# A change to a kernel

A Trainium2 kernel in raw Bass. Each change is traced through the code before it is run; then its result is given, and at the end why.

## The inputs

From the reference program:

~~~python
D_MODEL = 1024
BATCH = 1
SEQ = 512
DEPTH = 2
PLE_DIM = 256
N_EVEN = (DEPTH + 1) // 2
N_ODD = DEPTH // 2
A_WIDTH = D_MODEL // 2
A_GROUPS = 4
A_GROUP_DIM = A_WIDTH // A_GROUPS
A_CHUNK = 128
B_HEADS = 4
B_HEAD_DIM = (D_MODEL // 2) // B_HEADS
B_WIDTH = B_HEADS * B_HEAD_DIM
B_CONV = 4
B_CHUNK = 64
C_HEADS = 8
C_HEAD_DIM = D_MODEL // (2 * C_HEADS)
C_VALUE_DIM = 2 * C_HEAD_DIM
Q_BLOCK = 128
D_FF = 4 * D_MODEL
EVEN_IN = 2 * A_WIDTH + 4 * B_WIDTH + 2 * B_HEADS
NORM_EPS = 1e-6
RES_SCALE = 0.5
CHUNK = 64
CONV_DIM = D_MODEL // 2
CONV_WIDTH = 3
HG_HEADS = 4
HG_DK = 128
HG_DV = (D_MODEL // 2) // HG_HEADS
HG_FDIM = HG_HEADS * HG_DK
HG_WIDTH = HG_HEADS * HG_DV
SB_HEADS = 16
SB_HEAD_DIM = D_MODEL // SB_HEADS
SB_WIDTH = SB_HEADS * SB_HEAD_DIM
D_FF_2 = 4 * D_MODEL
N_EVEN_2 = (DEPTH + 1) // 2
N_ODD_2 = DEPTH // 2
AB_IN = 3 * CONV_DIM + 2 * HG_FDIM + 2 * HG_WIDTH
AB_MIX = CONV_DIM + HG_WIDTH
EPS = 1e-6
_drawn_inputs = setup_inputs
def setup_inputs(seed=0):
    out = dict(first_inputs(seed))
    for name, value in second_inputs(seed + 1).items():
        if name != "x":
            out[name + "_2"] = value
    return out
def setup_inputs(seed=0):
    import zlib
    import numpy as np
    out = dict(_drawn_inputs(seed))
    spreads = {}
    factors = {'gmlp_v_gain': 3.249,
     'attn_q_gain': 2.854,
     'attn_k_gain': 3.046,
     'ln_ple': 4.688,
     'norm_mix_2': 6.713,
     'norm_mlp_2': 46.01,
     'hg_norm_2': 200.0,
     'lb_logits_2': 8.0,
     'q_norm_2': 200.0,
     'k_norm_2': 200.0,
     'w_qkv_2': 8.0,
     'w_out_c_2': 8.0}
    for name, (base, spread) in spreads.items():
        noise = np.random.default_rng([zlib.crc32(name.encode()), seed]).standard_normal(out[name].shape)
        drawn = base * np.exp(spread * noise) if base else spread * noise
        out[name] = __import__('jax').numpy.asarray(drawn.astype(out[name].dtype))
    for name, factor in factors.items():
        out[name] = (out[name] * factor).astype(out[name].dtype)
    return out
~~~

## The kernel

This version passes the check below. Parts that the changes do not touch are left out, as marked.

~~~python
import math
from contextlib import ExitStack
import concourse.bass as bass
from concourse import mybir
F32 = mybir.dt.float32
F32R = mybir.dt.float32r
I32 = mybir.dt.int32
U32 = mybir.dt.uint32
ALU = mybir.AluOpType
ACT = mybir.ActivationFunctionType
AX_X = mybir.AxisListType.X
P = 128
T = 512
NT = T // P
D = 1024
ND = D // P
# ... lines 17 to 22 left out
class Steps:
    def __init__(self, sem, names, first=0):
        self.sem, self.names, self.n, self.first = sem, list(names), 0, first
        assert len(set(self.names)) == len(self.names)
    def __call__(self, name):
        assert self.names[self.n % len(self.names)] == name, (self.names[self.n % len(self.names)], name)
        self.n += 1
        return self.sem, 1
    def at(self, unit, name):
        return self.sem, (unit - self.first) * len(self.names) + self.names.index(name) + 1
    def before(self, unit):
        return self.sem, unit * len(self.names)
def vector_rows():
    rows, at = [], 0
# ... lines 37 to 49 left out
def program(nc: bass.Bass, dram, out, upto="end"):
    rows, col, n_tables = vector_rows()
    ctx = ExitStack()
    with ctx:
        def sb(name, shape, dt=F32):
            return ctx.enter_context(nc.sbuf_tensor(name, shape, dt))
        def sem(name):
            return ctx.enter_context(nc.semaphore(name))
# ... lines 58 to 62 left out
        w_raw = sb("w_raw", [P, 4, ND, P])
        w_hi = sb("w_hi", [P, 4, ND, P], F32R)
        w_lo = sb("w_lo", [P, 4, ND, P], F32R)
# ... lines 66 to 68 left out
        ident = sb("ident", [P, P])
        ones = sb("ones", [P, P])
# ... lines 71 to 74 left out
        ident_r = sb("ident_r", [P, P], F32R)
# ... lines 76 to 80 left out
        small = sb("small", [P, 96])
# ... lines 82 to 86 left out
        ps = [ctx.enter_context(nc.psum_tensor(f"ps{i}", [P, T], F32)) for i in range(2)]
        pair = [ctx.enter_context(nc.psum_tensor(f"pair{i}", [P, 2, T], F32)) for i in range(3)]
        ps += [pair[i // 2][:, i % 2, :] for i in range(6)]
        w_load = [sem(f"w_load{s}") for s in range(4)]
        w_cut_hi = sem("w_cut_hi")
        w_ready = sem("w_ready")
        mm_done = sem("mm_done")
        bank_free = [sem(f"bank_free{j}") for j in range(4)]
        phase_end = {e: sem(f"phase_end_{e}") for e in ("pe", "act", "dve")}
        def loaded(q, j):
            return w_load[j], 16 * q + 16
        def ready(q, j):
            return w_ready, 4 * q + j + 1
        def done(q, j):
            return mm_done, 4 * q + j + 1
        def freed(q, j):
            return bank_free[j], q + 1
# ... lines 104 to 116 left out
        quads, n_quads = {}, 0
# ... lines 118 to 140 left out
        out_sent = sem("out_sent")
# ... lines 142 to 164 left out
        def blocks(a):
            return a.rearrange("p (b t) -> p b t", t=P)
        def over_blocks(mask):
            return mask.unsqueeze(1).to_broadcast([P, NT, P])
# ... lines 169 to 224 left out
        def weight_chunk(sp, q, j, src):
            if not (isinstance(q, int) and q == 0):
                sp.wait_ge(*ready(q - 1, j))
            sp.dma_start(w_raw[:, j, :, :], src.rearrange("(k p) n -> p k n", p=P)).then_inc(w_load[j], 16)
        def half_chunk(sp, q, j, src):
            sp.wait_ge(*ready(q - 1, j))
            sp.dma_start(w_raw[:, j, :, :].rearrange("p (k n) c -> p k (n c)", n=2),
                         src.rearrange("(k p) m -> p k m", p=P)).then_inc(w_load[j], 16)
# ... lines 233 to 263 left out
        def mlp_stream(sp, i, quarter):
            w1, w2 = mlp_w[i]
            for n in range(16):
# ... lines 267 to 269 left out
                else:
                    weight_chunk(sp, q, n % 4, w2[bass.ds(quarter * 1024, 1024), (n - 8) * P:(n - 7) * P])
        def with_ada(i, quarter):
            return i < 2 and quarter is not LAST_QUARTER
# ... lines 274 to 276 left out
            return range(8 + 8 * (n - 8) // 6, 8 + 8 * (n - 7) // 6) if n < 14 else range(0)
        def ada_load_one(queue, layer, quarter, m):
            part, k = divmod(m, ND)
            queue.wait_ge(ada_read, 16 * quarter + (48 * layer + m + 1))
            src = dram["ada_w_2"][layer][k * P:(k + 1) * P, bass.ds(quarter * 2 * D + part * D, D)]
            queue.dma_start(ada_w[:, m % 4, :], src).then_inc(ada_load[m % 4], 16)
# ... lines 283 to 288 stand in the diff
        def cut_hi(q, j):
            for k in HALVES:
                last = nc.gpsimd.tensor_scalar(w_hi[:, j, k, :], w_raw[:, j, k, :], 1.0, 1.0, ALU.mult, ALU.mult)
            last.then_inc(w_cut_hi, 1)
        def cut_lo(pool, q, j):
            pool.wait_ge(w_cut_hi, 4 * q + j + 1)
            for k in QUARTERS:
                last = nc.gpsimd.tensor_tensor(w_lo[:, j, k, :], w_raw[:, j, k, :], w_hi[:, j, k, :].bitcast(F32),
                                               ALU.subtract)
            last.then_inc(w_ready, 1)
        def slot_free():
            nc.gpsimd.tensor_tensor(slot_mark[:, 0:1], slot_mark[:, 1:2], slot_mark[:, 1:2], ALU.subtract)
# ... lines 301 to 307 stand in the diff
            with pool.Fori(1, n_quads) as q:
                for j in range(4):
                    pool.wait_ge(*loaded(q, j))
                    pool.wait_ge(*done(q - 1, j))
                    slot_free()
                    cut_hi(q, j)
                    cut_lo(pool, q, j)
        def dense(pe, q, j, hi, lo, rhs_ready=None, ks=range(ND), wide=False, apart=None):
            if ks[0] == 0:
# ... lines 317 to 319 left out
                elif j >= 2 and not wide:
                    pe.wait_ge(bank_free[j - 2], q + 1)
                elif not (isinstance(q, int) and q == 0):
                    if j < 2:
                        pe.wait_ge(bank_free[j + 2], q)
                    if wide:
                        pe.wait_ge(bank_free[j], q)
# ... lines 327 to 335 left out
        def dense_pair(pe, first, second, hi, lo, rhs_ready, wide=False, within=None, ahead=None, lag=3):
# ... lines 337 to 346 left out
        consts_ready = sem("consts_ready")
# ... lines 348 to 350 left out
        y_half = [sem("y_half0"), sem("y_half1")]
        y_turned, first_hi, first_lo = sem("y_turned"), sem("first_hi"), sem("first_lo")
# ... lines 353 to 362 left out
        def small_loads():
# ... lines 364 to 370 left out
            loads.append((lam_in[:, :, :], dram["diff_lambda"].to_broadcast([P, 4, 64])))
            loads.append((gates_b[:, 0:4], dram["gdn_a_log"].to_broadcast([P, 4])))
            loads.append((gates_b[:, 4:8], dram["gdn_dt_bias"].to_broadcast([P, 4])))
            loads.append((gmlp_ws[:, :, :], dram["gmlp_ws"][0].rearrange("g t s -> t g s")))
            loads.append((gmlp_bs[:, :, :], dram["gmlp_bs"].to_broadcast([P, 4, P])))
            loads.append((gates_w[:, :, :], dram["w_in_e"][0].rearrange("(k p) n -> p k n", p=P)[:, :, 3072:3080]))
            return loads
        BY_ACT = 11
        def load_small(queue, some):
            with nc.allow_non_contiguous_dma(reason="eight columns of w_in_e"):
                for dst, src in some:
                    queue.dma_start(dst, src).then_inc(small_load, 16)
# ... lines 383 to 393 stand in the diff
        rows_in_table = [max(at + n - t * P for _, at, n in rows if at // P == t) for t in range(n_tables)]
        n_small = 16 * (len(rows) + 4 + 6 - 1)
        def setup_gpsimd():
            nc.gpsimd.iota(idx[:, :], [[1, P]], base=0, channel_multiplier=-1,
                           allow_small_or_imprecise_dtypes=True).then_inc(iota_done, 1)
            nc.gpsimd.iota(s_idx, [[0, P]], base=0, channel_multiplier=1).then_inc(iota_done, 1)
            nc.gpsimd.iota(t_idx, [[1, P]], base=0, channel_multiplier=0).then_inc(iota_done, 1)
# ... lines 401 to 408 stand in the diff
                nc.scalar.activation(tt[:, 0:2, :].rearrange("p a t -> p (a t)"), x_in[:, b, :], ACT.Square,
                                     accum_out=squares_sum[:, b:b + 1]).then_inc(*token("sq"))
                act.wait_ge(*token.at(b, "sq"))
                nc.scalar.activation(token_ln[:, b:b + 1], squares_sum[:, b:b + 1], ACT.Ln, scale=1.0 / D, bias=eps_col
                                     ).then_inc(*token("ln"))
# ... lines 414 to 419 stand in the diff
                nc.scalar.activation(x_hi[:, k, :], ps[2 + k % 4][:, :], ACT.Identity, scale=vt[:, k:k + 1]
                                     ).then_inc(first_hi, 1)
        def small_exps(act):
            act.wait_ge(for_act, 1)
            nc.scalar.activation(small[:, 40:42], small[:, 38:40], ACT.Exp).then_inc(acted, 1)
# ... lines 425 to 442 stand in the diff
                r = rows_in_table[t]
                last = nc.tensor.transpose(ps[4][:, t * P:t * P + r], table_in[0:r, t, :], ident[0:r, 0:r])
            last.then_inc(table_turned, 1)
            for g in range(4):
                last = nc.tensor.transpose(ps[5][:, g * P:(g + 1) * P], gmlp_ws[:, g, :], ident[:, :])
            last.then_inc(ws_turned, 1)
        def raw_turn(pe, r):
            b, half = divmod(r, 2)
            if r:
                pe.wait_ge(raw_copied, r)
            for n in range(4):
                last = nc.tensor.transpose(ps[7][:, n * P:(n + 1) * P], x_in[:, b, (4 * half + n) * P:(4 * half + n + 1) * P],
                                           ident[:, :])
            last.then_inc(raw_turned, 1)
        def raw_copy(v, r):
            b, half = divmod(r, 2)
            v.wait_ge(raw_turned, r + 1)
            nc.vector.tensor_copy(h[:, 4 * half:4 * half + 4, b * P:(b + 1) * P], blocks(ps[7][:, :])).then_inc(raw_copied, 1)
        def ada_sum(pe, layer, quarter, part):
            pe.wait_ge(ada_summed, 2 * quarter + (6 * layer + part + 1))
# ... lines 463 to 466 left out
        def ada_product(v, layer, quarter, m):
            part, k = divmod(m, ND)
            acc, w = ada_acc[:, part, :], ada_w[:, m % 4, :]
            v.wait_ge(ada_load[m % 4], 64 * quarter + (192 * layer + 16 * (m // 4 + 1)))
            if k:
                v.wait_ge(ada_read, 16 * quarter + (4 + 48 * layer + m))
                ins = nc.vector.scalar_tensor_tensor(out=acc, in0=w, scalar=c_silu[:, k:k + 1], in1=acc,
                                                     op0=ALU.mult, op1=ALU.add)
            else:
                v.wait_ge(ada_turned, 2 * quarter + (6 * layer + part + 1))
                ins = nc.vector.tensor_scalar(acc, w, c_silu[:, 0:1], None, ALU.mult)
            ins.then_inc(ada_read, 1)
            if k == ND - 1:
                v.wait_ge(ada_read, 16 * quarter + (4 + 48 * layer + m + 1))
                nc.vector.tensor_copy(small[:, 36:37], ones[:, 0:1]).then_inc(ada_summed, 1)
        def ada_finish(v, layer):
            v.wait_ge(ada_turned, 6 * layer + 8)
            at = 48 * layer
            nc.vector.tensor_tensor(mod[:, at:at + 48], ps[6][:, 0:48], vt[:, col["ada_b_2"] + at:col["ada_b_2"] + at + 48],
                                    ALU.add).then_inc(mod_ready, 1)
# ... lines 487 to 492 left out
        def link(ins):
            chain[0] += 1
            ins.then_inc(setup_dve, 1)
            nc.vector.wait_ge(setup_dve, chain[0])
        def setup_vector(v):
            link(nc.vector.memset(ones[:, :], 1.0))
            link(nc.vector.memset(small[:, :], 0.0))
            link(nc.vector.memset(eps_col, EPS))
            v.wait_ge(iota_done, 3)
            link(nc.vector.tensor_scalar(ident[:, :], idx[:, :], 0.0, None, ALU.is_equal))
            nc.vector.tensor_copy(small[:, 33:34], ones[:, 0:1]).then_inc(consts_ready, 1)
# ... lines 504 to 509 stand in the diff
            nc.vector.tensor_copy(vt[:, 0:ND], ps[6][:, 0:ND]).then_inc(gain_ready, 1)
            v.wait_ge(gain_ready, 1)
            for b in range(NT):
                v.wait_ge(*token.at(b, "rs"))
                for half in range(2):
                    s = slice(half * T, half * T + T)
                    nc.vector.tensor_scalar(y[:, b, s], x_in[:, b, s], token_rs[:, b:b + 1], None, ALU.mult
                                            ).then_inc(y_half[half], 1)
            for k in range(ND):
                v.wait_ge(first_hi, k + 1)
                nc.vector.scalar_tensor_tensor(out=x_lo[:, k, :], in0=ps[2 + k % 4][:, :], scalar=vt[:, k:k + 1],
                                               in1=x_hi[:, k, :].bitcast(F32), op0=ALU.mult, op1=ALU.subtract
                                               ).then_inc(first_lo, 1)
# ... lines 523 to 547 left out
        def small_first(v):
# ... lines 549 to 551 left out
            nc.vector.tensor_copy(small[:, 34:35], ones[:, 0:1]).then_inc(for_act, 1)
# ... lines 553 to 557 left out
            nc.vector.tensor_copy(small[:, 35:36], ones[:, 0:1]).then_inc(for_act, 1)
# ... lines 559 to 604 left out
        def norm_add(v, i, k):
# ... lines 606 to 608 left out
            nc.vector.tensor_tensor(rb[:, 1, :], rb[:, 1, :], squares(i, k), ALU.add).then_inc(*norm_dve(f"acc{k}"))
        def norm_add_last(v, i):
            if i in RAW_INTO:
                v.wait_ge(*norm_act.at(i, "sq6"))
                v.wait_ge(*norm_dve.at(i, "acc5"))
                nc.vector.tensor_tensor(rb[:, 1, :], rb[:, 1, :], squares(i, ND - 2), ALU.add).then_inc(raw_sum, 1)
# ... lines 615 to 618 left out
                nc.vector.tensor_tensor(rb[:, 1, :], rb[:, 1, :], squares(i, ND - 1), ALU.add).then_inc(raw_sum, 1)
# ... lines 620 to 641 left out
        def norm_tensor(pe, i):
            if i in RAW_INTO:
                pe.wait_ge(raw_sum, 2 * i)
                nc.tensor.matmul(norm_bank(i)[:, :], ones[:, :], rb[:, 1, :], start=True, stop=True).then_inc(*norm_pe("sum"))
# ... lines 646 to 651 left out
            nc.tensor.matmul(norm_bank(i)[:, :], ones[:, :], sq[:, 0, :], start=False, stop=True).then_inc(*norm_pe("sum"))
# ... lines 653 to 670 left out
        def full_low(v, i, k, tiles):
            f = FULL.index(i)
            v.wait_ge(*full_act.at(f, f"hi{k}"))
            nc.vector.scalar_tensor_tensor(out=x_lo[:, k, :], in0=tiles[:, k % 3, :], scalar=norm_gain(i, k)[1],
                                           in1=x_hi[:, k, :].bitcast(F32), op0=ALU.add,
                                           op1=ALU.subtract).then_inc(*full_dve(f"lo{k}"))
# ... lines 677 to 688 left out
        def gate_col(block2_layer, half, n):
            if block2_layer is None:
                return 1.0
            c = 48 * block2_layer + 24 * half + 16 + n
            return mod[:, c:c + 1]
        def add_chunk(v, q, j, n, gate, wide=False):
            v.wait_ge(*done(q, j))
            bank = ps[j] if wide else ps[j % 2]
            nc.vector.scalar_tensor_tensor(out=h[:, n, :], in0=bank[:, :], scalar=gate, in1=h[:, n, :],
                                           op0=ALU.mult, op1=ALU.add).then_inc(bank_free[j], 1)
# ... lines 699 to 708 left out
        def half_part(pe, name, half, n, places, mixed=None):
# ... lines 710 to 712 left out
            for k in places:
                if k == 0:
                    pe.wait_ge(*ready(q, j))
                if k == 0 and in_bank_0(name, half):
                    pe.wait_ge(*(half_added(name, half, n - 1) if n else freed(q - 1, 3)))
                elif k == 0:
                    if n == 0 and half == 0 and name == "out_ab":
                        pe.wait_ge(*freed(q - 1, 1))
                    elif n < 2:
                        pe.wait_ge(*freed(q - 1, 2))
                        pe.wait_ge(*freed(q - 1, 3))
# ... lines 724 to 727 left out
                    if n >= 2 and n % 2:
                        pe.wait_ge(*freed(q, j - 1))
# ... lines 730 to 741 left out
        def add_half(v, name, half, n, gate):
            v.wait_ge(*half_done(name, half, n))
            nc.vector.scalar_tensor_tensor(out=h[:, n, :], in0=half_bank(name, half, n)[:, :], scalar=gate,
                                           in1=h[:, n, :], op0=ALU.mult, op1=ALU.add
                                           ).then_inc(bank_free[n // 2] if n % 2 else out_added, 1)
# ... lines 747 to 781 left out
        def is_last(quarter):
            return quarter is LAST_QUARTER
        def mlp_tensor(pe, i, norm_before):
# ... lines 785 to 788 left out
            for u, q, quarter in mlp_quarters(pe, i, i < 2):
                dense_pair(pe, (q, 0), (q, 1), *inner, normed(norm_before), wide=True, lag=3 if norm_before in RAW_INTO else 1,
                           within=first_sum if isinstance(quarter, int) else None)
                for n in range(2, 8):
                    dense(pe, q + n // 4, n % 4, *inner, wide=True)
                dense_pair(pe, (q + 2, 0), (q + 2, 1), *mid, lambda k: mlp_dve.at(u, f"lo{k}"), wide=True)
# ... lines 795 to 800 stand in the diff
            mid_hi, _ = mlp_tiles(i)[1]
            if norm_before in RAW_INTO:
                norm_root(act, norm_before)
            for u, q, quarter in mlp_quarters(act, i):
                def ada_loads(n):
                    if with_ada(i, quarter):
                        for m in ada_pieces_at(n):
                            ada_load_one(act, i, quarter, m)
                ada_loads(0)
                ada_loads(1)
                for n in range(8):
                    act.wait_ge(*freed(q + n // 4, n % 4))
# ... lines 813 to 815 left out
                    act.wait_ge(*mlp_act.at(u, f"square{n}"))
                    nc.scalar.activation(mid_hi[:, n, :], tt[:, n % 3, :], ACT.Copy).then_inc(*mlp_act(f"hi{n}"))
                    ada_loads(n + 2)
                for n in range(10, 14):
                    ada_loads(n)
            if next_norm is not None:
# ... lines 822 to 827 stand in the diff
                v.wait_ge(*norm_act.at(norm_before, "rstd"))
            if i == 0:
                small_last(v)
                for slot in range(4):
                    nc.vector.tensor_copy(small[:, 35:36], ones[:, 0:1]).then_inc(ada_read, 1)
                    v.wait_ge(ada_read, slot + 1)
                for slot in range(2):
                    nc.vector.tensor_copy(small[:, 35:36], ones[:, 0:1]).then_inc(ada_turned, 1)
                    v.wait_ge(ada_turned, slot + 1)
            for u, q, quarter in mlp_quarters(v, i):
                def beside(n):
                    if with_ada(i, quarter):
                        for m in ada_pieces_at(n):
                            ada_product(v, i, quarter, m)
                def rest(n):
                    v.wait_ge(*mlp_act.at(u, f"hi{n}"))
                    nc.vector.tensor_tensor(mid_lo[:, n, :], tt[:, n % 3, :], mid_hi[:, n, :].bitcast(F32),
                                            ALU.subtract).then_inc(*mlp_dve(f"lo{n}"))
                for n in range(8):
                    v.wait_ge(*done(q + n // 4, n % 4))
                    if n >= 2:
                        v.wait_ge(*mlp_act.at(u, f"square{n - 2}"))
                    if norm_before in RAW_INTO:
                        nc.vector.scalar_tensor_tensor(out=relu[:, n % 2, :], in0=ps[n % 4][:, :], scalar=0.0, in1=rs[:, :],
                                                       op0=ALU.max, op1=ALU.mult).then_inc(bank_free[n % 4], 1)
                    else:
                        nc.vector.tensor_scalar(relu[:, n % 2, :], ps[n % 4][:, :], 0.0, None, ALU.max
                                                ).then_inc(bank_free[n % 4], 1)
                    if n:
                        rest(n - 1)
# ... lines 858 to 864 stand in the diff
                if is_last(quarter) and i < 2:
                    ada_finish(v, i)
        arena_at[0] = 0
        ple_w = take([2, D])
        p_in = take([NT, 256])
        p_t = take([2, T])
        ple_gate = take([2, T])
        ple_pe = Steps(sem("ple_pe"), ["p0", "p1"] + [f"proj{n}" for n in range(8)])
        ple_act = Steps(sem("ple_act"), ["p0", "p1"])
        ple_dve = Steps(sem("ple_dve"), [f"mul{n}" for n in range(8)] + ["add"])
        def ple_loads(act, i):
            act.dma_start(ple_w[:, :, :], dram["w_ple_proj"][i].rearrange("(k p) n -> p k n", p=P)).then_inc(ple_load, 16)
            act.dma_start(p_in[:, :, :], dram["p"][i][0].rearrange("(b p) n -> p b n", p=P)).then_inc(ple_load, 16)
        def ple_tensor(pe, i, norm_before):
            q = quads[f"ple{i}"]
            def turned_p():
                pe.wait_ge(ple_load, 32 * i + 32)
                pe.wait_ge(*freed(q - 1, 3))
# ... lines 883 to 900 left out
        def ple_scalar(act, i, norm_before, next_norm):
            for k in range(2):
                act.wait_ge(*ple_pe.at(i, f"p{k}"))
                nc.scalar.activation(p_t[:, k, :], ps[3 + k][:, :], ACT.Copy).then_inc(*ple_act(f"p{k}"))
            norm_root(act, norm_before)
            q = quads[f"ple{i}"]
            for n in range(8):
                act.wait_ge(*freed(q + n // 4, n % 4))
# ... lines 909 to 916 left out
        def ple_vector(v, i, norm_before, next_norm):
            q = quads[f"ple{i}"]
            def logits(n):
                v.wait_ge(*done(q + n // 4, n % 4))
                nc.vector.tensor_tensor(ple_gate[:, n % 2, :], ps[n % 2][:, :], rs[:, :], ALU.mult
                                        ).then_inc(bank_free[n % 4], 1)
# ... lines 923 to 926 left out
            for n in range(8):
# ... lines 928 to 936 left out
                nc.vector.tensor_tensor(h[:, n, :], h[:, n, :], tt[:, n % 3, :], ALU.add).then_inc(ple_add, 1)
# ... lines 938 to 959 left out
        def gmlp_tensor(pe):
            dense_pair(pe, *gmlp_chunks(0), x_hi, x_lo, normed(0), ahead=lambda k: y_turn(pe, k + 4) if k < 4 else None)
            for g in range(4):
# ... lines 963 to 972 left out
                pe.wait_ge(*freed(*gmlp_chunks(g)[1]))
                nc.tensor.matmul(ps[2][:, :], ones[:, :], gm_v, start=True, stop=True).then_inc(*gmlp_pe("mean"))
# ... lines 975 to 978 left out
                nc.tensor.matmul(ps[3][:, :], ones[:, :], sq[:, 0, :], start=True, stop=True).then_inc(*gmlp_pe("var"))
# ... lines 980 to 1011 left out
        def gmlp_scalar(act):
            def front(g):
                for (q, j), bufs in zip(gmlp_chunks(g), (gm_us, gm_vs)):
                    act.wait_ge(*done(q, j))
                    if g >= 2:
                        act.wait_ge(*gmlp_dve.at(g - 2, "us"))
                    nc.scalar.activation(bufs[:, g % 2, :], ps[j % 2][:, :], ACT.Gelu_apprx_tanh
                                         ).then_inc(bank_free[j], 1)
# ... lines 1020 to 1022 left out
            def high(g):
                act.wait_ge(*gmlp_dve.at(g, "us"))
                nc.scalar.activation(m_hi[:, g, :], tt[:, 0, :], ACT.Copy).then_inc(gm_hi, 1)
            front(0)
            for g in range(4):
# ... lines 1028 to 1042 left out
                nc.scalar.activation(gm_nat.rearrange("p b t -> p (b t)"), ps[4][:, :], ACT.Copy).then_inc(*gmlp_act("nat"))
# ... lines 1044 to 1058 left out
        def gmlp_vector(v):
# ... lines 1060 to 1063 left out
            for g in range(4):
                gm_u, gm_v = gm_us[:, g % 2, :], gm_vs[:, g % 2, :]
                v.wait_ge(*freed(*gmlp_chunks(g)[1]))
                v.wait_ge(*gmlp_pe.at(g, "mean"))
                nc.vector.scalar_tensor_tensor(out=gm_xc, in0=ps[2][:, :], scalar=-1.0 / P, in1=gm_v, op0=ALU.mult,
                                               op1=ALU.add).then_inc(*gmlp_dve("xc"))
# ... lines 1070 to 1097 left out
                nc.vector.scalar_tensor_tensor(out=blocks(gm_s), in0=blocks(ps[5][:, :]), scalar=vt[:, c:c + 1],
                                               in1=over_blocks(gmlp_bs[:, g, :]), op0=ALU.mult,
                                               op1=ALU.add).then_inc(*gmlp_dve("s"))
# ... lines 1101 to 1135 left out
        def gates_raw(act):
            act.wait_ge(*gates_pe.at(0, "logits"))
            nc.scalar.activation(ga_raw[0:8, :], ps[6][0:8, :], ACT.Copy).then_inc(*gates_act("raw"))
# ... lines 1139 to 1148 left out
        def gates_first(v):
            v.wait_ge(*gates_pe.at(0, "turn"))
            logits = ps[6][:, 0:32].rearrange("p (b e) -> p b e", e=8)
            nc.vector.tensor_tensor(ga_x, logits[:, :, 4:8], gates_b[:, 4:8].unsqueeze(1).to_broadcast([P, NT, 4]),
                                    ALU.add).then_inc(*gates_dve("x"))
        def gates_rest(v):
# ... lines 1155 to 1157 left out
            nc.vector.scalar_tensor_tensor(out=ga_x, in0=ga_x, scalar=0.0, in1=ga_e, op0=ALU.max,
                                           op1=ALU.add).then_inc(*gates_dve("sp"))
# ... lines 1160 to 1393 left out
        def delta_conv(v, u, i, steps=range(4)):
            x, buf = (("q", dl_q), ("k", dl_k), ("v", dl_v))[i]
            src = ps[i % 2]
            for n in steps:
                t = taps[:, 3 * (3 - n) + i:3 * (3 - n) + i + 1]
                if n == 0:
                    v.wait_ge(*dconv_dve.at(u, "taps"))
                    v.wait_ge(*done(quads["delta"] + u, i))
                    ins = nc.vector.tensor_scalar(buf, src[:, :], t, None, ALU.mult)
                else:
                    v.wait_ge(*dconv_dve.at(u, f"{x}_tap{n - 1}"))
                    ins = nc.vector.scalar_tensor_tensor(out=buf[:, n:T], in0=src[:, 0:T - n], scalar=t,
# ... lines 1406 to 1474 left out
                nc.vector.tensor_tensor(dl_at, ps[4][:, :], dl_dtb, ALU.mult).then_inc(*delta_dve("at"))
# ... lines 1476 to 1547 left out
        class Front:
# ... lines 1549 to 1577 left out
            def parts(self, pe, u, i, half):
# ... lines 1579 to 1584 left out
                x, w, ks = ((("v", u, range(0, 4)), ("v", u, range(4, 8))),
# ... lines 1586 to 2102 left out
        def hgrn_tensor(pe):
# ... lines 2104 to 2142 left out
            for u in range(4):
# ... lines 2144 to 2160 left out
                pe.wait_ge(*freed(*hgrn_chunk(u, "v")))
# ... lines 2162 to 2192 left out
        def hgrn_scalar(act):
            def conv(n):
                if n:
                    act.wait_ge(*conv_dve.at(n - 1, "t"))
                for c, buf in enumerate((cv_b, cv_c)):
                    q, j = conv_chunk(n, c)
                    act.wait_ge(*done(q, j))
                    nc.scalar.activation(buf, ps[j % 2][:, :], ACT.Copy).then_inc(bank_free[j], 1)
            def conv_high(n):
                act.wait_ge(*conv_dve.at(n, "t"))
                nc.scalar.activation(m_hi[:, n, :], tt[:, 0, :], ACT.Copy).then_inc(*conv_act("hi"))
            def gates(u):
                q, j = hgrn_chunk(u, "f")
                act.wait_ge(*done(q, j))
                nc.scalar.activation(hg_f, hgrn_bank(u, "f")[:, :], ACT.Sigmoid).then_inc(bank_free[j], 1)
                q, j = hgrn_chunk(u, "g")
                act.wait_ge(*done(q, j))
# ... lines 2210 to 2216 left out
            def plain(u, x, buf):
                q, j = hgrn_chunk(u, x)
                act.wait_ge(*done(q, j))
                nc.scalar.activation(buf, hgrn_bank(u, x)[:, :], ACT.Copy).then_inc(bank_free[j], 1)
# ... lines 2221 to 2230 left out
            def o_high(u):
                act.wait_ge(*hout_dve.at(u, "o_g"))
                nc.scalar.activation(m_hi[:, 4 + u, :], tt[:, 0, :], ACT.Copy).then_inc(*hout_act("o_hi"))
# ... lines 2234 to 2243 left out
            for u in range(4):
# ... lines 2245 to 2253 left out
                nc.scalar.activation(hg_vn, ps[7][:, :], ACT.Copy).then_inc(*hgrn_act("vn"))
                decay(u, 4)
                act.wait_ge(*hgrn_pe.at(u, "k_turn"))
                nc.scalar.activation(hg_kn, ps[5][:, :], ACT.Copy).then_inc(*hgrn_act("kn"))
# ... lines 2258 to 2269 left out
                nc.scalar.activation(hg_o, ps[2][:, :], ACT.Copy).then_inc(*hout_act("o_raw"))
# ... lines 2271 to 2274 left out
        def hgrn_vector(v):
            nc.vector.memset(hg_reset, 1.0).then_inc(hg_reset_done, 1)
            v.wait_ge(hg_reset_done, 1)
            nc.vector.memset(blocks(hg_reset)[:, :, 0:1], 0.0).then_inc(hg_reset_done, 1)
            v.wait_ge(hg_reset_done, 2)
            def conv(n):
                q, j = conv_chunk(n, 2)
                v.wait_ge(*done(q, j))
                v.wait_ge(*freed(*conv_chunk(n, 1)))
                nc.vector.tensor_tensor(cv_u, ps[j % 2][:, :], cv_c, ALU.mult).then_inc(bank_free[j], 1)
                v.wait_ge(*freed(q, j))
# ... lines 2286 to 2293 left out
                v.wait_ge(*freed(*conv_chunk(n, 0)))
# ... lines 2295 to 2298 left out
            def forget(u):
                q, j = hgrn_chunk(u, "f")
                v.wait_ge(*freed(q, j))
# ... lines 2302 to 2304 left out
                nc.vector.tensor_scalar(hg_ks[:, u % 2, :], hg_f, -1.0, 1.0, ALU.mult, ALU.add).then_inc(*hfront_dve("k"))
            def gate(u):
# ... lines 2307 to 2309 left out
                nc.vector.tensor_tensor(g, hgrn_bank(u, "g")[:, :], g, ALU.mult).then_inc(bank_free[j], 1)
# ... lines 2311 to 2324 left out
            def joined(u, l):
# ... lines 2326 to 2329 left out
                if l == 0:
                    v.wait_ge(*freed(*hgrn_chunk(u, "q")))
# ... lines 2332 to 2346 left out
            def gated(u):
# ... lines 2348 to 2352 left out
                v.wait_ge(*freed(*hgrn_chunk(u, "g")))
# ... lines 2354 to 2367 left out
            for u in range(4):
# ... lines 2369 to 2418 left out
                for b in (1, 2):
                    s, last_token = slice(b * P, (b + 1) * P), (b + 1) * P - 1
                    v.wait_ge(*hgrn_dve.at(u, f"s{b - 1}"))
                    nc.vector.scalar_tensor_tensor(out=hg_s[:, b, :], in0=hg_s[:, b - 1, :],
                                                   scalar=hg_eb[:, last_token:last_token + 1], in1=ps[7][:, s],
                                                   op0=ALU.mult, op1=ALU.add).then_inc(*hgrn_dve(f"s{b}"))
# ... lines 2425 to 2433 left out
        def project(name, next_norm, mixed, layer2=None, last_sum=None):
            return (lambda e: project_tensor(e, name, mixed, last_sum), lambda e: project_scalar(e, name, next_norm),
                    lambda e: project_vector(e, name, layer2, next_norm))
        def mlp(i, norm_before, next_norm, layer2=None):
# ... lines 2438 to 2450 left out
        plan = [("", (opening(setup_tensor, gmlp_tensor), opening(setup_scalar, gmlp_scalar),
                      opening(setup_vector, gmlp_vector)))]
        if has("delta"):
            plan += [("loose", (delta_tensor, delta_scalar, delta_vector))]
# ... lines 2455 to 2462 left out
            plan += [("loose", (attn_tensor, attn_scalar, attn_vector))]
# ... lines 2464 to 2470 left out
        if has("conv"):
            plan += [("loose", norm(6)), ("loose", (hgrn_tensor, hgrn_scalar, hgrn_vector))]
        if has("out_ab"):
            plan += [("loose", project("out_ab", 7, mixed_by(hout_dve, 4), 0,
                                       last_sum=lambda pe: hgrn_summed(pe, 3)))]
        if has("mlp2"):
            plan += [("loose", norm(7)), ("loose", mlp(2, 7, 8, 0))]
        if has("stick"):
            plan += [("loose", norm(8)), ("loose", (stick_tensor, stick_scalar, stick_vector))]
        if has("out_c"):
            plan += [("loose", project("out_c", 9, lambda k: (st_lo, k + 1), 1))]
        if has("mlp3"):
# ... lines 2483 to 2511 stand in the diff
            setup_sync(sp)
            stream(sp)
            finish_sync(sp)
        @block.gpsimd
        def _(pool):
# ... lines 2517 to 2519 left out
        def _(pe):
            ph = Phases(pe, "pe")
            for fence, phase in plan:
# ... lines 2523 to 2527 left out
        def _(act):
# ... lines 2529 to 2535 left out
        def _(v):
# ... lines 2537 to 2547 left out
def kernel(**inputs):
# ... lines 2549 to 2553 left out
    arrays, dram = {}, {}
    for name in _INS:
        a = _np.ascontiguousarray(inputs[name])
        arrays[f"in_{name}_dram"] = a
        dram[name] = nc.dram_tensor(f"in_{name}_dram", a.shape, _mybir.dt.from_np(a.dtype), kind="ExternalInput").ap()
# ... lines 2559 to 2562 left out
~~~

## The check

Each version is built for the chip and then run in the instruction-level simulator with its race detector on. The run must end, and the outputs must be finite and agree with the reference within bounds. A version can fail by a data race, a semaphore race, a deadlock, NaN or inf, wrong values, a read of memory that it has not written, or a refusal by the build. The simulator fills memory that was never written with NaN and refuses most reads of bytes that still belong to an earlier tile. The race detector takes semaphore waits and drains, with what follows from them, as order. Queue order serves between TensorE's matmuls and transposes, except in the row-tile case below; on another engine it does not order a compute instruction's write after an earlier compute instruction's read, whatever the distance. It also counts as data races, when nothing orders them, two engines on one PSUM bank and 32-partition quadrant, reads included; two matmuls from different row tiles of one tiling mode into one bank and quadrant; and two Pool instructions in which different Q7 cores both read or both write the same 16 partitions, the cores being counted from each operand's start partition. A wait on an engine's compute instruction covers its earlier compute instructions. Most reads of SBUF or PSUM bytes last written under another tensor's name are refused, padding included.

## Change 1, to the kernel above

~~~diff
--- before.py
+++ after.py
@@ -283,6 +283,7 @@
         def gmlp_weight(sp, c):
             weight_chunk(sp, quads["gmlp"] + c // 4, c % 4,
                          dram["w_in_e"][0][:, bass.ds((c % 2) * 512 + (c // 2) * P, P)])
+        first_half, first_cut = sem("first_half"), sem("first_cut")
         slot_mark, slot_marked = sb("slot_mark", [P, 2]), sem("slot_marked")
         HALVES = [slice(k, k + 4) for k in range(0, ND, 4)]
         QUARTERS = [slice(k, k + 2) for k in range(0, ND, 2)]
@@ -301,7 +302,19 @@
         def cut_stream(pool):
             nc.gpsimd.memset(slot_mark[:, 1:2], 0.0).then_inc(slot_marked, 1)
             pool.wait_ge(slot_marked, 1)
-            for j in range(4):
+            pool.wait_ge(first_half, 16)
+            nc.gpsimd.tensor_scalar(w_hi[:, 0, 0:4, :], w_raw[:, 0, 0:4, :], 1.0, 1.0, ALU.mult, ALU.mult).then_inc(first_cut, 1)
+            pool.wait_ge(first_cut, 1)
+            for k in QUARTERS[0:2]:
+                nc.gpsimd.tensor_tensor(w_lo[:, 0, k, :], w_raw[:, 0, k, :], w_hi[:, 0, k, :].bitcast(F32), ALU.subtract)
+            pool.wait_ge(*loaded(0, 0))
+            nc.gpsimd.tensor_scalar(w_hi[:, 0, 4:8, :], w_raw[:, 0, 4:8, :], 1.0, 1.0, ALU.mult, ALU.mult).then_inc(w_cut_hi, 1)
+            pool.wait_ge(w_cut_hi, 1)
+            for k in QUARTERS[2:4]:
+                last = nc.gpsimd.tensor_tensor(w_lo[:, 0, k, :], w_raw[:, 0, k, :], w_hi[:, 0, k, :].bitcast(F32),
+                                               ALU.subtract)
+            last.then_inc(w_ready, 1)
+            for j in range(1, 4):
                 pool.wait_ge(*loaded(0, j))
                 cut_hi(0, j)
                 cut_lo(pool, 0, j)
@@ -383,11 +396,15 @@
         def setup_sync(sp):
             def x_rows(b):
                 sp.dma_start(x_in[:, b, :], dram["x"][0][b * P:(b + 1) * P, :]).then_inc(x_block[b], 16)
+            def first_weight(ks, landed):
+                sp.dma_start(w_raw[:, 0, ks, :],
+                             dram["w_in_e"][0][:, 0:P].rearrange("(k p) n -> p k n", p=P)[:, ks, :]).then_inc(landed, 16)
             x_rows(0)
             x_rows(1)
-            gmlp_weight(sp, 0)
+            first_weight(HALVES[0], first_half)
             x_rows(2)
             x_rows(3)
+            first_weight(HALVES[1], w_load[0])
             for c in range(1, 4):
                 gmlp_weight(sp, c)
             load_small(sp, small_loads()[BY_ACT:])
@@ -401,8 +418,8 @@
         def setup_scalar(act):
             gain, *others = small_loads()[:BY_ACT]
             act.dma_start(*gain).then_inc(gain_load, 16)
-            load_small(act, others)
             exp_and_ln()
+            load_small(act, others[:5])
             act.wait_ge(consts_ready, 1)
             for b in range(NT):
                 act.wait_ge(x_block[b], 16)
@@ -414,6 +431,9 @@
                 act.wait_ge(*token.at(b, "ln"))
                 nc.scalar.activation(token_rs[:, b:b + 1], token_ln[:, b:b + 1], ACT.Exp, scale=-0.5
                                      ).then_inc(*token("rs"))
+                if b == 1:
+                    load_small(act, others[5:8])
+            load_small(act, others[8:])
             act.wait_ge(gain_ready, 1)
             for k in range(ND):
                 act.wait_ge(y_turned, k + 1)
@@ -425,18 +445,28 @@
             act.wait_ge(for_act, 2)
             nc.scalar.activation(small[:, 56:68], small[:, 44:56], ACT.Exp).then_inc(acted, 1)
         def y_turn(pe, n):
-            pe.wait_ge(y_half[n // 4], NT)
-            if n >= 4:
-                pe.wait_ge(first_lo, n - 3)
+            pe.wait_ge(y_half[1], NT)
+            pe.wait_ge(first_lo, n - 3)
             for b in range(NT):
                 last = nc.tensor.transpose(ps[2 + n % 4][:, b * P:(b + 1) * P], y[:, b, n * P:(n + 1) * P], ident[:, :])
             last.then_inc(y_turned, 1)
         def setup_tensor(pe):
+            def unread_passes(n):
+                for _ in range(n):
+                    nc.tensor.matmul(blocks(ps[1][:, :]), ident_r[:, :], over_blocks(ident_r[:, :]), start=True, stop=True)
             pe.wait_ge(consts_ready, 1)
             pe.wait_ge(gain_load, 16)
             nc.tensor.transpose(ps[6][:, 0:ND], table_in[0:ND, 0, :], ident[0:ND, 0:ND]).then_inc(gain_turned, 1)
-            for n in range(4):
-                y_turn(pe, n)
+            pe.wait_ge(consts_ready, 2)
+            unread_passes(16)
+            for b in range(NT):
+                if b > 1:
+                    unread_passes(4)
+                pe.wait_ge(y_half[0], b + 1)
+                for n in range(4):
+                    last = nc.tensor.transpose(ps[2 + n][:, b * P:(b + 1) * P], y[:, b, n * P:(n + 1) * P], ident[:, :])
+                    if b == NT - 1:
+                        last.then_inc(y_turned, 1)
         def tables_turned(pe):
             pe.wait_ge(small_load, n_small)
             for t in range(n_tables):
@@ -504,6 +534,7 @@
             link(nc.vector.tensor_scalar(upper[:, :], idx[:, :], 0.0, None, ALU.is_ge))
             link(nc.vector.tensor_scalar(upper_s[:, :], idx[:, :], 0.0, None, ALU.is_gt))
             link(nc.vector.tensor_copy(ident_r[:, :], ident[:, :]))
+            nc.vector.tensor_copy(small[:, 33:34], ones[:, 0:1]).then_inc(consts_ready, 1)
             link(nc.vector.tensor_scalar(barred[:, :], upper[:, :], -BIG, None, ALU.mult))
             link(nc.vector.tensor_scalar(lower_s[:, :], idx[:, :], 0.0, None, ALU.is_lt))
             v.wait_ge(gain_turned, 1)
@@ -795,6 +826,8 @@
                 for n in range(1, 8):
                     if n > 1:
                         dense(pe, q + 2 + n // 4, n % 4, *mid, wide=True)
+                    if i == 3 and is_last(quarter) and 1 <= n <= 5:
+                        finish_turn(pe, n - 1)
                     if with_ada(i, quarter) and n in (1, 6):
                         ada_sum(pe, i, quarter, n // 4)
         def mlp_scalar(act, i, norm_before, next_norm):
@@ -822,6 +855,9 @@
                 for n in range(8):
                     act.wait_ge(*freed(q + 2 + n // 4, n % 4))
                     norm_square(act, next_norm, n)
+            else:
+                for n in range(7):
+                    finish_take(act, n)
         def mlp_vector(v, i, layer2, norm_before, next_norm):
             mid_hi, mid_lo = mlp_tiles(i)[1]
             if norm_before in RAW_INTO:
@@ -858,7 +894,10 @@
                     beside(n)
                 rest(7)
                 for n in range(8):
-                    add_chunk(v, q + 2 + n // 4, n % 4, n, gate_col(layer2, 1, n), wide=True)
+                    if i == 3 and is_last(quarter):
+                        finish_add(v, q + 2 + n // 4, n % 4, n, gate_col(layer2, 1, n))
+                    else:
+                        add_chunk(v, q + 2 + n // 4, n % 4, n, gate_col(layer2, 1, n), wide=True)
                     beside(8 + n)
                     if is_last(quarter) and next_norm is not None:
                         norm_add_behind(v, next_norm, n)
@@ -2483,29 +2522,58 @@
             plan += [("loose", norm(9)), ("loose", mlp(3, 9, None, 1))]
         arena_at[0] = 0
         out_rows = take([NT, D])
-        fin_pe = Steps(sem("fin_pe"), [f"b{i}" for i in range(8)])
-        fin_act = Steps(sem("fin_act"), [f"b{i}" for i in range(8)])
+        FIN_STEPS = [f"n{n}" for n in range(7)]
+        FIN_HALVES = [slice(0, 2), slice(2, 4)]
+        fin_pe, fin_act = Steps(sem("fin_pe"), FIN_STEPS), Steps(sem("fin_act"), FIN_STEPS)
+        last_added, last_turned, last_taken = sem("last_added"), sem("last_turned"), sem("last_taken")
+        out_blocks = out[0].rearrange("(b p) d -> p b d", p=P)
+        def finish_add(v, q, j, n, gate):
+            v.wait_ge(*done(q, j))
+            for s in [slice(0, T)] if n < 7 else [slice(0, T // 2), slice(T // 2, T)]:
+                ins = nc.vector.scalar_tensor_tensor(out=h[:, n, s], in0=ps[j][:, s], scalar=gate, in1=h[:, n, s],
+                                                     op0=ALU.mult, op1=ALU.add)
+                if n < 7:
+                    ins.then_inc(bank_free[j], 1)
+                else:
+                    ins.then_inc(last_added, 1)
+        def finish_turn(pe, n):
+            pe.wait_ge(*freed(quads["mlp3"] + 14 + n // 4, n % 4))
+            if n >= 4:
+                pe.wait_ge(*fin_act.at(0, f"n{n - 4}"))
+            for b in range(NT):
+                last = nc.tensor.transpose(ps[4 + n % 4][:, b * P:(b + 1) * P], h[:, n, b * P:(b + 1) * P], ident[:, :])
+            last.then_inc(*fin_pe(f"n{n}"))
+        def finish_take(act, n):
+            act.wait_ge(*fin_pe.at(0, f"n{n}"))
+            nc.scalar.activation(out_rows[:, :, n * P:(n + 1) * P], blocks(ps[4 + n % 4][:, :]), ACT.Copy
+                                 ).then_inc(*fin_act(f"n{n}"))
         def finish_tensor(pe):
-            for i in range(8):
-                b, half = divmod(i, 2)
-                if i >= 2:
-                    pe.wait_ge(*fin_act.at(0, f"b{i - 2}"))
-                for n in range(4):
-                    last = nc.tensor.transpose(ps[2 + i % 2][:, n * P:(n + 1) * P],
-                                               h[:, 4 * half + n, b * P:(b + 1) * P], ident[:, :])
-                last.then_inc(*fin_pe(f"b{i}"))
+            finish_turn(pe, 5)
+            finish_turn(pe, 6)
+            pe.wait_ge(*fin_act.at(0, "n3"))
+            for i, half in enumerate(FIN_HALVES):
+                pe.wait_ge(last_added, i + 1)
+                for b in range(half.start, half.stop):
+                    last = nc.tensor.transpose(ps[7][:, b * P:(b + 1) * P], h[:, 7, b * P:(b + 1) * P], ident[:, :])
+                last.then_inc(last_turned, 1)
         def finish_scalar(act):
-            for i in range(8):
-                b, half = divmod(i, 2)
-                act.wait_ge(*fin_pe.at(0, f"b{i}"))
-                nc.scalar.activation(out_rows[:, b, half * T:(half + 1) * T], ps[2 + i % 2][:, :],
-                                     ACT.Copy).then_inc(*fin_act(f"b{i}"))
+            act.wait_ge(last_taken, 2)
+            act.dma_start(out_blocks[:, FIN_HALVES[1], 7 * P:D], out_rows[:, FIN_HALVES[1], 7 * P:D]).then_inc(out_sent, 16)
+        def finish_vector(v):
+            for i, half in enumerate(FIN_HALVES):
+                v.wait_ge(last_turned, i + 1)
+                nc.vector.tensor_copy(out_rows[:, half, 7 * P:D], blocks(ps[7][:, :])[:, half, :]).then_inc(last_taken, 1)
         def finish_sync(sp):
-            for b in range(NT):
-                sp.wait_ge(*fin_act.at(0, f"b{2 * b + 1}"))
-                sp.dma_start(out[0][b * P:(b + 1) * P, :], out_rows[:, b, :]).then_inc(out_sent, 16)
-            sp.wait_ge(out_sent, 16 * NT)
-        plan += [("", (finish_tensor, finish_scalar, None))]
+            for n in (0, 2, 4):
+                sp.wait_ge(*fin_act.at(0, f"n{n + 1}"))
+                s = slice(n * P, (n + 2) * P)
+                sp.dma_start(out_blocks[:, :, s], out_rows[:, :, s]).then_inc(out_sent, 16)
+            sp.wait_ge(*fin_act.at(0, "n6"))
+            sp.dma_start(out_blocks[:, :, 6 * P:7 * P], out_rows[:, :, 6 * P:7 * P]).then_inc(out_sent, 16)
+            sp.wait_ge(last_taken, 1)
+            sp.dma_start(out_blocks[:, FIN_HALVES[0], 7 * P:D], out_rows[:, FIN_HALVES[0], 7 * P:D]).then_inc(out_sent, 16)
+            sp.wait_ge(out_sent, 16 * 6)
+        plan += [("loose", (finish_tensor, finish_scalar, finish_vector))]
         block = ctx.enter_context(nc.Block())
         @block.sync
         def _(sp):
~~~

### Trace

1. The hunks, in order.
 - Semaphores `first_half` and `first_cut` are added.
 - `cut_stream`: weight chunk 0 is cut in two halves (`w_raw`, `w_hi`, `w_lo`, slot 0).
 - `setup_sync`: that chunk arrives by two DMAs, counted on `first_half` and `w_load[0]`.
 - `setup_scalar`: the small loads are issued in three groups.
 - `y_turn` and `setup_tensor`: unread matmuls go into `ps[1]`, and the first four turns run block by block into `ps[2..5]`.
 - `setup_vector`: a second increment of `consts_ready`.
 - `mlp_tensor`, `mlp_scalar`, `mlp_vector`: for layer 3 they call `finish_turn`, `finish_take` and `finish_add`.
 - The finish is rewritten: `ps[4..7]`, `out_rows`, `last_added`, `last_turned`, `last_taken`, six output DMAs, and the fence becomes "loose".

2. Chunk 0 on Pool. Is every half landed before it is cut? `first_half` ≥ 16 covers `w_raw[:, 0, 0:4]`. `loaded(0, 0)` is `w_load[0]` ≥ 16, raised by the second DMA, which writes k 4..7. The first `w_hi` half raises `first_cut`, and the wait for 1 precedes the two `w_lo` subtractions. The second half raises `w_cut_hi` to 1, with its own wait. The last subtraction raises `w_ready` to 1. For j = 1 `cut_hi` makes `w_cut_hi` 2, and `cut_lo` waits for 4·0+1+1 = 2. Slot 0 is reloaded only after `ready(0, 0)`, an increment on Pool's last cut, which covers the earlier ones. Every operand starts at partition 0, so each Q7 core keeps to its own partitions. This closes.

3. Does the source agree? `gmlp_weight` for c = 0 took columns 0·512+0 to 128. `first_weight` takes `[:, 0:P]` with the same rearrange, then four k's, into `[P, 4, 128]`. The same bytes arrive.

4. Small loads: `others` holds BY_ACT − 1 = 10 entries, issued as 5 + 3 + 2. The printed consumer, `tables_turned`, waits for the full `n_small`, so the regrouping loses none.

5. `consts_ready`: the first increment follows `ident`; the second follows `link(...)` of `ident_r`, whose wait holds the queue until that copy is done. PE waits for 2 before `unread_passes`, so `ident_r` is written under its own name. The two writes of `small[:, 33:34]` have linked waits between them. The unread matmuls have a float32r stationary of 128 columns and a moving operand of 4×128 = 512 columns, and fill one bank, `ps[1]`, with `start=True`. The next users of `ps[1]` in this opening are PE's own matmuls, which the queue orders, and nothing reads the bank before them. This closes.

6. The block-wise turns: for b = 0..3 PE waits for `y_half[0]` ≥ b+1, and Vector raises it once per block. At b = 3 the turns of n = 0..3 raise `y_turned` to 1..4. Can Scalar read a bank that PE still fills? Scalar waits for k+1, when bank `ps[2+k]` has its last block and PE writes only later banks. `y_turn(4)` waits for `first_lo` ≥ 1, an increment on Vector's read, which itself waited for `first_hi`. Those reads are past, so this closes.

7. The tail of layer 3. PE issues dense n, then `finish_turn(n-1)` for n = 1..5, giving n0..n4; `finish_tensor` adds n5 and n6, so `Steps` sees its names in order. The constant 14 is 12 for the last quarter's first quad plus 2. `finish_turn(0)` waits for `bank_free[0]` of that quad, raised by `finish_add(0)`. `finish_turn(4)` writes `ps[4]` after `fin_act` n0; n5 and n6 wait for n1 and n2. Scalar reaches `finish_take` after its own quarters and waits only for `fin_pe`. No cycle shows. The n = 7 addition skips `bank_free[3]`, and no printed wait needs that count.

8. `out_rows` is taken at arena offset 0 and is now written while PE may still read `mid_hi` and `mid_lo`. Do they share bytes? `mlp_tiles` is among the left-out lines; nothing printed shows an overlap, so no fault is counted here. The rule behind "loose" in `Phases` is left out as well.

9. The n = 7 halves. `finish_add` writes `h[:, 7, 0:256]` and raises `last_added` to 1, then writes 256:512 and raises it to 2. PE: `pe.wait_ge(*fin_act.at(0, "n3"))` frees `ps[7]` from take 3. Trip i = 0 waits for `last_added` 1, turns b = 0, 1 into `ps[7]` columns 0..255 and raises `last_turned` to 1. Trip i = 1 waits for `last_added` 2, turns b = 2, 3 into `ps[7]` columns 256..511 and raises it to 2. The `h` reads are ordered after the additions.

10. Vector in `finish_vector`: trip 0 waits for `last_turned` 1 and runs `tensor_copy(out_rows[:, half, 7 * P:D], blocks(ps[7][:, :])[:, half, :])`, reading columns 0..255. Can PE's second pair of turns run at the same time? Its only wait is `last_added` ≥ 2, raised by the addition that Vector issued before this copy. `last_taken`, which the copy raises, is waited for by SP and Scalar only. So nothing orders PE's writes of b = 2, 3 against Vector's first copy, in either direction.

11. Are the two in one bank? `ps[7]` is `pair[2][:, 1, :]`: 512 fp32 = 2 KiB, one whole bank, and both accesses span all 128 partitions, so all four quadrants. The Trainium skill's page on PSUM says that a TensorE write and a VectorE read in one bank and quadrant collide even at disjoint columns. The disjoint column halves therefore do not help. `ps[3]`, which the second addition reads during the first turns, is another bank and is safe.

12. The DMAs: `out_sent` gets 3 + 1 + 1 on SP plus 1 on Scalar, so 16·6 is right, and each waits for its producers. Columns 896..1023 of the second half go after `last_taken` 2.

13. Weighing: the opening hunks close by their waits. The arena question cannot be settled from the printed lines. The unordered pair on `ps[7]`, PE turning b = 2, 3 beside Vector copying b = 0, 1, lacks order on every schedule. The race detector is expected to report it as a PSUM bank conflict.

Verdict before the run: it fails with a data race (chance of passing: 5 in 100).

### Result

The version failed with a data race.

~~~text
PsumBankConflict: PSUM bank conflict (core 0): DVE READ(pair2) and the earlier PE WRITE(pair2) both use PSUM bank 7, partitions 0-31, and nothing orders them: the earlier instruction is PE instruction #11354 and engine DVE is only synchronized with PE instructions through #11352.
Prior Instruction I-12698 :  PE Matmult out=[dt.float32@pair2_set+896:[[1024, 128], [1, 128]]] in=[dt.float32@ident_set:[[128, 128], [1, 128]], dt.float32@h_set+3968:[[4096, 128], [1, 128]]] start_tensor_calc=True stop_tensor_calc=True is_transpose=True tile_size=(128, 128) tile_position=(0, 0)  update:S[last_turned]++1
Current Instruction I-19169 : DVE TensorCopy wait:S[last_turned]>=1 out=[dt.float32@arena_set+896:[[12288, 128], [1024, 2], [1, 128]]] in=[dt.float32@pair2_set+512:[[1024, 128], [1, 256]]]  update:S[last_taken]++1
~~~

## Trying a fix

Steps 10 and 11 found it: PE #11354, the `b = 3` turn at `pair2_set+896`, shares bank 7 with the first `last_taken` copy, which covers PE only through #11352. The halves need separate banks; `ps[0]` keeps their overlap, and `finish_turn(4)` already waits for its last read.

~~~diff
--- before.py
+++ after.py
@@ -2555,5 +2555,5 @@
                 pe.wait_ge(last_added, i + 1)
                 for b in range(half.start, half.stop):
-                    last = nc.tensor.transpose(ps[7][:, b * P:(b + 1) * P], h[:, 7, b * P:(b + 1) * P], ident[:, :])
+                    last = nc.tensor.transpose((ps[7], ps[0])[i][:, b * P:(b + 1) * P], h[:, 7, b * P:(b + 1) * P], ident[:, :])
                 last.then_inc(last_turned, 1)
         def finish_scalar(act):
@@ -2563,5 +2563,5 @@
             for i, half in enumerate(FIN_HALVES):
                 v.wait_ge(last_turned, i + 1)
-                nc.vector.tensor_copy(out_rows[:, half, 7 * P:D], blocks(ps[7][:, :])[:, half, :]).then_inc(last_taken, 1)
+                nc.vector.tensor_copy(out_rows[:, half, 7 * P:D], blocks((ps[7], ps[0])[i][:, :])[:, half, :]).then_inc(last_taken, 1)
         def finish_sync(sp):
             for n in (0, 2, 4):
~~~

Vector copies the first half from `ps[7]` while PE may write only `ps[0]`; the second copy waits for `last_turned` 2. The last earlier read of `ps[0]` is the n = 4 addition, covered by the wait in `finish_turn(4)`, and Scalar reads only `ps[5]` and `ps[6]` that late. Counts and space stay unchanged. The remaining risk is a later fault hidden by this message, such as the arena overlap that step 8 left open; it seems small. Chance of passing: 88 in 100.

The patched version passed the check.

The run confirms that `ps[7]` for the first half and `ps[0]` for the second end the conflict, and that nothing hidden behind it fails the check; the patched version was not run on a chip. It cures the fault, adds no wait and gives up nothing of the change. The forecast's "Scalar reads only `ps[5]` and `ps[6]` that late" is false: PE waits only for take "n3", so Scalar may still read `ps[4]`, which the patch leaves alone.

## Why change 1 failed

The rule is that TensorE's write and VectorE's read of one PSUM bank and 32-partition quadrant need an order between them, whichever columns they touch. It is stated in the check and on the Trainium skill's PSUM page.

Before the change the finish alternated `ps[2 + i % 2]`, filled each bank with one whole group of four turns, and let PE reuse a bank only after `fin_act` of i − 2.

By the same page, an overlap of such a write and read raises PSUM_COLLISION and can corrupt the read, so a chip overlapping them would be harmed; not run.

The trace in hindsight. The forecast before the first run was right, and steps 10 and 11 decided it. Step 8 rested on left-out lines (`mlp_tiles`, the arena, `Phases`) and rightly counted no fault; the patched version still takes `out_rows` at the same offset, so the check found no fault there. Step 7's reading that no cycle shows is supported too: the failing run got past those turns, since PE's turn of b = 3 stands behind n0 to n6 in its queue, and the patched version ran to the end.

To carry over. When a tail is split into halves so that one engine drains a PSUM tile while TensorE fills the rest, check whether both halves lie in one bank and quadrant: disjoint columns do not separate them, so look for a wait in either direction.
